# A change to a kernel

A Trainium2 kernel in Tile. Each change is traced through the code before it is run; then its result is given, and at the end why.

## The inputs

From the reference program:

~~~python
D_MODEL = 1024
BATCH = 1
SEQ = 512
DEPTH = 1
CHUNK = 64
MIX_WIDTH = D_MODEL
CONV_W = MIX_WIDTH // 2
LRU_W = MIX_WIDTH - CONV_W
N_CONV_HEADS = 8
N_LRU_HEADS = 8
CONV_HD = CONV_W // N_CONV_HEADS
LRU_HD = LRU_W // N_LRU_HEADS
SHORT_CONV_K = 3
LRU_CONV_K = 4
LRU_C = 8.0
N_IN = 3 * CONV_W + 2 * LRU_W
PEER_HEADS = 8
PEER_TOPK = 16
N_KEYS = 128
N_EXPERTS = N_KEYS * N_KEYS
PEER_DK = 128
PEER_DK_HALF = PEER_DK // 2
PEER_BLOCK = 128
EPS = 1e-6
MIX_WIDTH_2 = D_MODEL
MOBA_WIDTH = MIX_WIDTH_2 // 2
MOBA_HEAD_DIM = 64
MOBA_HEADS = MOBA_WIDTH // MOBA_HEAD_DIM
MOBA_BLOCK = 256
MOBA_TOPK = 3
QUERY_CHUNK = 128
GDN_WIDTH = MIX_WIDTH_2 - MOBA_WIDTH
GDN_HEAD_DIM = 128
GDN_HEADS = GDN_WIDTH // GDN_HEAD_DIM
GDN_CONV = 4
GDN_CHUNK = 64
IN_SPLITS = (MOBA_WIDTH,) * 4 + (GDN_WIDTH,) * 4 + (GDN_HEADS, GDN_HEADS)
IN_WIDTH = sum(IN_SPLITS)
RMS_EPS = 1e-6
NEG_INF = -1e30
_drawn_inputs = setup_inputs
def setup_inputs(seed=0):
    out = dict(first_inputs(seed))
    for name, value in second_inputs(seed + 1).items():
        if name != "x":
            out[name + "_2"] = value
    return out
def setup_inputs(seed=0):
    import zlib
    import numpy as np
    out = dict(_drawn_inputs(seed))
    spreads = {}
    factors = {'norm1_g': 3.989, 'b_r': 8.0, 'b_i': 8.0, 'gn_a': 7.615, 'gn_b': 7.588, 'norm2_g': 5.241}
    for name, (base, spread) in spreads.items():
        noise = np.random.default_rng([zlib.crc32(name.encode()), seed]).standard_normal(out[name].shape)
        drawn = base * np.exp(spread * noise) if base else spread * noise
        out[name] = __import__('jax').numpy.asarray(drawn.astype(out[name].dtype))
    for name, factor in factors.items():
        out[name] = (out[name] * factor).astype(out[name].dtype)
    return out
~~~

## The kernel

This version passes the check below. Parts that the changes do not touch are left out, as marked.

~~~python
import math
from contextlib import ExitStack
import numpy as np
import concourse.bass as bass
import concourse.tile as tile
from concourse import mybir
F32 = mybir.dt.float32
F32R = mybir.dt.float32r
F16 = mybir.dt.float16
I32 = mybir.dt.int32
U32 = mybir.dt.uint32
AF = mybir.ActivationFunctionType
OP = mybir.AluOpType
AX = mybir.AxisListType
PSUM = bass.MemoryType.PSUM
DRAM = bass.MemoryType.DRAM
P = 128
T = 512
D = 1024
KC = 8
NK = 128
HP = 8
TK = 16
TD = 384
GT = 32
NG = TD // GT
GN = 4
NF = 16
LAG = 50
HELD = 3
OG = 8
WRAW = 2
GRATE = 2.8
GRATE2 = 1.3
EPS = 1e-6
BIG = 1e30
GSCALE = 2.0 ** 14
_COLS = {}
# ... lines 39 to 46 left out
NCOLS = _n
_CA = {}
# ... lines 49 to 52 left out
NCA = _n
_CB = {}
# ... lines 55 to 58 left out
NCB = _n
def _shape_constants():
    p = np.arange(P)
    ca = np.zeros((P, NCA), np.float32)
    ca[:, slice(*_CA["ident"])] = np.eye(P)
    ca[:, slice(*_CA["ones"])] = 1.0
    ca[:, slice(*_CA["iota"])] = p[None, :]
    ca[:, _CA["misc"][0]] = EPS
    ca[:, _CA["misc"][0] + 1] = 1.0
# ... lines 68 to 70 left out
    low = p[:, None] >= p[None, :]
    cb[:, slice(*_CB["mnegT"])] = np.where(low.T, 0.0, -BIG)
    cb[:, slice(*_CB["tri"])] = low.T
    k = np.arange(-384, 128)
    rel = (k[None, :] - p[:, None]).astype(np.float32)
    cb[:, slice(*_CB["alibi"])] = np.where(rel <= 0, rel, -BIG)
    for n in range(7):
        b = 1 << n
# ... lines 79 to 85 left out
def _split(k, src, H, L):
    nc = k.nc
    copy = nc.scalar.activation(out=H, in_=src, func=AF.Copy)
    nc.vector.tensor_tensor(out=L, in0=src, in1=H.bitcast(F32), op=OP.subtract)
    return copy
def _mm3(k, ps, lH, lL, rH, rL, start, stop):
    nc = k.nc
    nc.tensor.matmul(out=ps, lhsT=lH, rhs=rH, start=start, stop=False)
    nc.tensor.matmul(out=ps, lhsT=lH, rhs=rL, start=False, stop=False)
    return nc.tensor.matmul(out=ps, lhsT=lL, rhs=rH, start=False, stop=stop)
OHB = 2
PLAN = [(18, 8), (18, 56), (12, 32)]
ORDER = [20, 16, 24, 21, 17, 25, 22, 18, 26, 23, 19, 27, 0, 4, 8, 12, 1, 5, 9, 13, 2, 6, 10, 14, 3, 7, 11, 15, 28, 29, 30, 31]
class _Weights:
    def __init__(self, k, srcs):
        self.k, self.srcs, self.raw, self.parts = k, srcs, [], []
    def get(self):
        k = self.k
        while self.srcs and len(self.raw) < 2:
            self.load()
        while self.raw and len(self.parts) < 2:
            self.split()
        return self.parts.pop(0)
    def first(self):
        self.load()
        self.split()
    def load(self):
        k = self.k
        t = k.wp.tile([P, KC, P], F32, name="wraw", tag="wraw", bufs=WRAW)
        k.nc.sync.dma_start(out=t, in_=self.srcs.pop(0))
        self.raw.append(t)
    def split(self):
        k = self.k
        H = k.wp.tile([P, KC, P], F32R, name="wH", tag="wH", bufs=2)
        L = k.wp.tile([P, KC, P], F32R, name="wL", tag="wL", bufs=2)
        self.last = _split(k, self.raw.pop(0), H, L)
        if self.srcs:
            self.load()
        self.parts.append((H, L))
def _token_sums(k, pps, groups, tag, bufs):
    nc = k.nc
    ps = pps.tile([P, T], F32, name="ps_ts", tag=tag, bufs=bufs)
    for i, sq in enumerate(groups):
        for tb in range(4):
            for m, q in enumerate(sq):
                nc.tensor.matmul(out=ps[:, i * 4 + tb:i * 4 + tb + 1], lhsT=q[:, tb * P:(tb + 1) * P],
                                 rhs=k.ones[:, 0:1], start=m == 0, stop=m == len(sq) - 1)
    return ps[:, 0:4 * len(groups)]
def _rstd(k, out, src, scale):
    k.nc.scalar.activation(out=out, in_=src, func=AF.Sqrt, scale=scale, bias=k.eps)
    k.nc.vector.reciprocal(out=out, in_=out)
def _row_of(k, pool, pps, vals, tag, bufs):
    nc = k.nc
    dg = pool.tile([P, 4, P], F32, name="dg", tag="dg", bufs=2)
    nc.vector.tensor_tensor(out=dg, in0=k.ident.rearrange("p (o n) -> p o n", o=1).broadcast_to([P, 4, P]),
                            in1=vals.rearrange("p (b o) -> p b o", o=1).broadcast_to([P, 4, P]), op=OP.mult)
    ps = pps.tile([P, T], F32, name="ps_row", tag=tag, bufs=bufs)
    nc.tensor.matmul(out=ps, lhsT=k.ones, rhs=dg.rearrange("p a b -> p (a b)"), start=True, stop=True)
    return ps
def _row_by_transposes(k, pps, block, tag, bufs):
    ps = pps.tile([P, 4, P], F32, name="ps_row", tag=tag, bufs=bufs)
    for tb in range(4):
        k.row_end = k.nc.tensor.transpose(ps[:, tb, :], block(tb), k.ident)
    return ps.rearrange("p a b -> p (a b)")
def _log1p_of_exp(k, pool, e, n, name):
    nc = k.nc
    z = pool.tile([P, n], F32, name=name + "_z", bufs=1)
    z2 = pool.tile([P, n], F32, name=name + "_z2", bufs=1)
    p = pool.tile([P, n], F32, name=name + "_p", bufs=1)
# ... lines 155 to 164 left out
def _softplus(k, pool, x, n, name):
    return _softplus_of(k, pool, x, _exp_of_minus_abs(k, pool, x, n, name), n, name)
def _exp_of_minus_abs(k, pool, x, n, name):
    a = pool.tile([P, n], F32, name=name + "_a", bufs=1)
    k.nc.scalar.activation(out=a, in_=x, func=AF.Abs)
    k.nc.scalar.activation(out=a, in_=a, func=AF.Exp, scale=-1.0)
    return a
def _softplus_of(k, pool, x, a, n, name):
    p = _log1p_of_exp(k, pool, a, n, name)
    k.nc.vector.scalar_tensor_tensor(out=p, in0=x, scalar=0.0, in1=p, op0=OP.max, op1=OP.add)
    return p
def _modulation_column(k, w, cb, n):
    o = k.ada[:, n:n + 1]
    k.nc.vector.scalar_tensor_tensor(out=w, in0=w, scalar=1.0, in1=cb, op0=OP.mult, op1=OP.mult, accum_out=o)
    return o
def _phase1(k):
    nc, tc, I = k.nc, k.tc, k.I
    with tc.tile_pool(name="p1", bufs=1, reuse_waits="tile") as p1, \
         tc.tile_pool(name="ps1", bufs=1, space=PSUM, reuse_waits="tile") as pps:
        def tile_(name, tag, bufs, shape=(P, T), dt=F32):
            return p1.tile(list(shape), dt, name=name, tag=tag, bufs=bufs)
        def bank(tag, bufs, shape=(P, T)):
            return pps.tile(list(shape), F32, name="ps_" + tag, tag=tag, bufs=bufs)
        c1 = p1.tile([1, D], F32, name="c1")
        nc.sync.dma_start(out=c1, in_=I["c"].rearrange("(o d) -> o d", o=1))
        xT = p1.tile([P, KC, T], F32, name="xT")
# ... lines 191 to 193 left out
        root = p1.tile([P, 1], F32, name="root")
# ... lines 195 to 197 left out
        cb = p1.tile([P, D], F32, name="cb")
        for h in range(2):
            ps = bank("gp", 2)
            nc.tensor.matmul(out=ps, lhsT=k.ones[0:1, :], rhs=c1[:, h * T:(h + 1) * T], start=True, stop=True)
            nc.scalar.activation(out=cb[:, h * T:(h + 1) * T], in_=ps, func=AF.Copy)
        warm = bank("gp", 2)
        def keep_busy(n):
            for i in range(n):
                nc.tensor.matmul(out=warm[:, 0:3 * P], lhsT=k.ones, rhs=k.busy, start=True, stop=True)
        keep_busy(3)
        def ada(s, dc):
            w = tile_("wada", "wada", 3, (P, D))
            nc.sync.dma_start(out=w, in_=I["wada"][s * 8 + dc])
            return _modulation_column(k, w, cb, s * 8 + dc)
        def ada_group(s, after):
            with tc.issue_after(after.ins):
                for dc in range(KC):
                    ada(s, dc)
            o = k.ada[:, s * 8:s * 8 + 8]
            nc.vector.tensor_tensor(out=o, in0=o, in1=k.col("b_ada", s * 8, 8), op=OP.add)
            return o
        sqs = []
        def add_square(dc, last):
            sq = tile_("sq8", ("th", "gc")[dc // 4], 4)
            nc.scalar.activation(out=sq, in_=xT[:, dc, :], func=AF.Square)
            sqs.append(sq)
            if 0 < dc <= last:
                return nc.vector.tensor_tensor(out=sqs[0], in0=sqs[0], in1=sq, op=OP.add)
        def rms_row(last):
            r = tile_("rms", "rms", 2, (P, 4))
            sums = _token_sums(k, pps, [[q] for q in sqs[0:1] + sqs[last + 1:]], "np", 2)
            if last < KC - 1:
                nc.vector.tensor_copy(out=r, in_=sums[:, 4:8])
                nc.vector.tensor_tensor(out=r, in0=r, in1=sums[:, 0:4], op=OP.add)
                sums = r
            _rstd(k, r, sums, 1.0 / D)
            sqs.clear()
            return _row_by_transposes(k, pps, lambda tb: r[:, tb:tb + 1].broadcast_to([P, P]), "np", 2)
        for dc in range(KC):
            added = add_square(dc, KC - 1)
        G1 = p1.tile([P, 8], F32, name="G1")
        nc.vector.scalar_tensor_tensor(out=G1, in0=k.col("b_ada", 8, 8), scalar=1.0, in1=k.col("norm1_g"),
                                       op0=OP.add, op1=OP.mult)
        row = tile_("rrow", "rrow", 1)
# ... lines 242 to 245 left out
        with tc.issue_after(k.row_end.ins):
            keep_busy(2)
        nc.scalar.activation(out=row, in_=rps, func=AF.Copy)
        hH, hL = k.new_hid()
        A1 = p1.tile([P, 8], F32, name="A1")
        first = [bank(*b) for b in (("zp", 4),) * 4 + (("np", 2), ("gp", 2)) * 2]
        for dc in range(KC):
# ... lines 253 to 255 left out
            A = A1[:, dc:dc + 1]
# ... lines 257 to 274 left out
            with tc.issue_after(scaled.ins):
                H, L = k.weights.get()
# ... lines 277 to 283 left out
        wri = p1.tile([P, 2, 4, P], F32, name="wri")
        nc.sync.dma_start(out=wri, in_=I["wri"])
        def zchunk(m):
            H, L = k.weights.get()
            ps = bank("zp", 4)
            for kc in range(KC):
                _mm3(k, ps, H[:, kc, :], L[:, kc, :], hH[:, kc, :], hL[:, kc, :], kc == 0, kc == KC - 1)
            return ps
        def conv(o, src, n, w, j, bias):
            wc = lambda i: k.col(w, i * 4 + j, 1)
            if bias is not None:
                nc.scalar.activation(out=o, in_=src, func=AF.Identity, scale=wc(n), bias=bias)
            else:
                nc.scalar.activation(out=o, in_=src, func=AF.Copy, scale=wc(n))
            for i in range(n - 1, -1, -1):
                z = n - i
                k.conv_end = nc.vector.scalar_tensor_tensor(out=o[:, z:T], in0=src[:, 0:T - z], scalar=wc(i),
                                                            in1=o[:, z:T], op0=OP.mult, op1=OP.add)
            return o
        xr = first[0:4]
        xc, rr, ii, tt, aa, gc = [], [], [], [], [], []
        for j in range(4):
            with tc.issue_after(k.conv_end.ins) if j else ExitStack():
                xc.append(conv(tile_("xc", "xc", 4), xr[j], 3, "conv_b", j, k.col("conv_b_b", j, 1)))
            gc.append(tile_("gcv", "gc", 4))
            nc.scalar.activation(out=gc[j], in_=first[4 + j], func=AF.Copy)
        with tc.issue_after(k.conv_end.ins):
            kc_ = _softplus_of(k, p1, k.neglam, ke, 4, "lru_k")
        nc.vector.tensor_scalar(out=kc_, in0=kc_, scalar1=8.0, scalar2=None, op0=OP.mult)
        nkc = p1.tile([P, 4], F32, name="nkc")
        nc.vector.tensor_scalar(out=nkc, in0=kc_, scalar1=-1.0, scalar2=None, op0=OP.mult)
        conv_b_end = k.conv_end
        for j in range(4):
            for g, lst, b in ((0, rr, "b_r"), (1, ii, "b_i")):
                ps = bank(("gp", "np")[g], 2)
                nc.tensor.matmul(out=ps, lhsT=wri[:, g, j, :], rhs=xc[j], start=True, stop=True)
                o = tile_("gate", "gate%d" % g, 4)
                gate = nc.scalar.activation(out=o, in_=ps, func=AF.Sigmoid, bias=k.col(b, j, 1))
# ... lines 322 to 347 left out
        def headnorm(ys, gname, m0):
            ps = bank("np", 2, (P, 4, 4, 2))
            ys = list(ys())
            for j, y in enumerate(ys):
                sq = tile_("sq", "sq", 2)
                nc.scalar.activation(out=sq, in_=y, func=AF.Square)
                for tb in range(4):
                    nc.tensor.matmul(out=ps[:, j, tb, :], lhsT=sq[:, tb * P:(tb + 1) * P], rhs=heads2,
                                     start=True, stop=True)
            r = tile_("hnr", "hnr", 2, (P, 4, 4, 2))
            _rstd(k, r, ps, 1.0 / 64)
            for j, y in enumerate(ys):
                rb = tile_("rb", "rb", 2, (P, 4, 2, 64))
                nc.scalar.activation(out=rb, func=AF.Copy,
                                     in_=r[:, j].rearrange("p b (n o) -> p b n o", o=1).broadcast_to([P, 4, 2, 64]))
                row = _row_by_transposes(k, pps, lambda tb: rb[:, tb].rearrange("p n o -> p (n o)"), "gp", 2)
# ... lines 364 to 366 left out
        def branch_b():
            for j in range(4):
                ps = zchunk(16 + j)
                g = tile_("gg", "gg", 4)
                with tc.issue_after(gate.ins):
                    nc.scalar.activation(out=g, in_=ps, func=AF.Gelu_apprx_tanh)
                nc.vector.tensor_tensor(out=hs[j], in0=hs[j], in1=g, op=OP.mult)
                yield hs[j]
        def branch_a():
            for j in range(4):
                ps = zchunk(j)
                nc.vector.tensor_tensor(out=cv[j], in0=cv[j], in1=ps, op=OP.mult)
                yield cv[j]
# ... lines 380 to 382 left out
        A2 = p1.tile([P, 8], F32, name="A2")
        nc.vector.scalar_tensor_tensor(out=A2, in0=sc2, scalar=1.0, in1=k.col("norm2_g"), op0=OP.add, op1=OP.mult)
        xa = []
        for m in range(KC):
            if m % 4 == 0:
                wo = [bank("zp", 4) for j in range(4)]
                for n in range(4):
                    H, L = k.weights.get()
# ... lines 391 to 397 left out
                                           op0=OP.mult, op1=OP.add)
            nc.sync.dma_start(out=k.x1d[m], in_=xT[:, m, :])
            add_square(m, KC - 2)
            xa.append(tile_("xa", ("gate0", "gate1")[m // 4], 4))
            nc.scalar.activation(out=xa[m], in_=xT[:, m, :], func=AF.Copy, scale=A2[:, m:m + 1])
        row = rms_row(KC - 2)
        k.h2H, k.h2L = k.new_hid()
        parts = []
        for dc in range(KC):
            t, sh = xa[dc], sh2[:, dc:dc + 1]
            H = k.h2H[:, dc, :]
            with tc.issue_after(parts[dc - 2].ins) if dc > 1 else ExitStack():
                nc.vector.tensor_tensor(out=t, in0=t, in1=row, op=OP.mult)
            nc.scalar.activation(out=H, in_=t, func=AF.Identity, bias=sh)
            parts.append(nc.vector.scalar_tensor_tensor(out=k.h2L[:, dc, :], in0=t, scalar=sh, in1=H.bitcast(F32),
                                                        op0=OP.add, op1=OP.subtract))
def _top16(k, pool, src, n, vals, idx):
    nc = k.nc
    work = pool.tile([P, NK], F32, name="work", tag="work", bufs=2)[:, 0:n]
    nc.vector.max(out=vals[:, 0:8], in_=src)
    nc.vector.match_replace(out=work, in_to_replace=vals[:, 0:8], in_values=src, imm_value=-3.0e38)
    nc.vector.max_index(out=idx[:, 0:8], in_max=vals[:, 0:8], in_values=src)
    nc.vector.max(out=vals[:, 8:16], in_=work)
    nc.vector.max_index(out=idx[:, 8:16], in_max=vals[:, 8:16], in_values=work)
def _lookup(k, pool, sel, table, out):
    nc = k.nc
    eq = pool.tile([P, TK, P], F16, name="eq", tag="eq", bufs=1)
    for s in range(TK):
        nc.vector.tensor_scalar(out=eq[:, s, :], in0=sel, scalar1=float(s), scalar2=None, op0=OP.is_equal)
    nc.vector.tensor_tensor(out=eq.rearrange("p s (r h) -> p s r h", h=HP),
                            in0=eq.rearrange("p s (r h) -> p s r h", h=HP),
                            in1=table.rearrange("p s (o h) -> p s o h", o=1).broadcast_to([P, TK, TK, HP]), op=OP.mult)
    for n in (8, 4, 2):
        nc.vector.tensor_tensor(out=eq[:, 0:n, :], in0=eq[:, 0:n, :], in1=eq[:, n:2 * n, :], op=OP.add)
    nc.vector.tensor_tensor(out=out, in0=eq[:, 0, :], in1=eq[:, 1, :], op=OP.add)
def _route(k, pool, ts, ti, i1, i2, g):
    nc = k.nc
    cand = pool.tile([P, HP, 112], F32, name="cand", tag="eq", bufs=1)
    s0 = ts[:, :, 0, :].rearrange("p h (a o) -> p h a o", o=1)
    s1 = ts[:, :, 1, :].rearrange("p h (o b) -> p h o b", o=1)
    nc.vector.tensor_tensor(out=cand[:, :, 0:64].rearrange("p h (a b) -> p h a b", b=16),
                            in0=s0[:, :, 0:4, :].broadcast_to([P, HP, 4, 16]),
                            in1=s1.broadcast_to([P, HP, 4, 16]), op=OP.add)
    nc.vector.tensor_tensor(out=cand[:, :, 64:112].rearrange("p h (a b) -> p h a b", b=4),
                            in0=s0[:, :, 4:16, :].broadcast_to([P, HP, 12, 4]),
                            in1=s1[:, :, :, 0:4].broadcast_to([P, HP, 12, 4]), op=OP.add)
    best = pool.tile([P, HP, TK], F32, name="best", tag="best", bufs=1)
    pos = pool.tile([P, HP, TK], U32, name="pos", tag="pos", bufs=1)
    for h in range(HP):
        _top16(k, pool, cand[:, h, :], 112, best[:, h, :], pos[:, h, :])
    def small(name, dt=F32):
        return pool.tile([P, HP, TK], dt, name=name, tag=name, bufs=1)
    posf, ge = small("posf"), small("ge")
    nc.vector.tensor_copy(out=posf, in_=pos)
    nc.vector.tensor_scalar(out=ge, in0=posf, scalar1=64.0, scalar2=None, op0=OP.is_ge)
    fl = []
    for name, op, arg in (("sh4", OP.logical_shift_right, 4), ("sh2", OP.logical_shift_right, 2),
                          ("an15", OP.bitwise_and, 15), ("an3", OP.bitwise_and, 3)):
        u = small("dec_u", U32)
        nc.vector.tensor_scalar(out=u, in0=pos, scalar1=arg, scalar2=None, op0=op)
        f = small(name)
        nc.vector.tensor_copy(out=f, in_=u)
        fl.append(f)
    kh = lambda t: t.rearrange("p (r h) -> p h r", h=HP)
    sel = []
    for a, b, off, name in ((fl[0], fl[1], -12.0, "sel1"), (fl[2], fl[3], 0.0, "sel2")):
        nc.vector.scalar_tensor_tensor(out=b, in0=b, scalar=off, in1=a, op0=OP.add, op1=OP.subtract)
        nc.vector.tensor_tensor(out=b, in0=b, in1=ge, op=OP.mult)
        o = pool.tile([P, P], F16, name=name, tag=name, bufs=1)
        nc.vector.tensor_tensor(out=kh(o), in0=a, in1=b, op=OP.add)
        sel.append(o)
    for c, out in ((0, i1), (1, i2)):
        tab = pool.tile([P, TK, HP], F16, name="tab", tag="tab", bufs=1)
        nc.vector.tensor_copy(out=tab.rearrange("p s h -> p h s"), in_=ti[:, :, c, :])
        _lookup(k, pool, sel[c], tab, out)
    top = best[:, :, 0:1].broadcast_to([P, HP, TK])
    e, sm = small("e"), pool.tile([P, HP], F32, name="esum", tag="esum", bufs=1)
    nc.vector.tensor_tensor(out=e, in0=best, in1=top, op=OP.subtract)
    nc.scalar.activation(out=e, in_=e, func=AF.Exp)
    nc.vector.tensor_reduce(out=sm, in_=e, axis=AX.X, op=OP.add)
    nc.vector.reciprocal(out=sm, in_=sm)
    nc.vector.tensor_tensor(out=kh(g), in0=e, in1=sm.rearrange("p (h o) -> p h o", o=1).broadcast_to([P, HP, TK]),
                            op=OP.mult)
def _peer(k, psum):
    nc, tc, I = k.nc, k.tc, k.I
    sb = ExitStack()
    pa = sb.enter_context(tc.tile_pool(name="pa", bufs=1, reuse_waits="tile"))
    rctx = ExitStack()
    pr = rctx.enter_context(tc.tile_pool(name="pr", bufs=1, side="right", reuse_waits="tile"))
    psS = psum.enter_context(tc.tile_pool(name="psS", bufs=2, space=PSUM, reuse_waits="tile"))
    k.psS = psS
    ring = {}
    gd = [k.dr.tile([NG, P, n, GT], F32, name="gd%d" % n) for n in (NF, NK - NF)]
    h2H, h2L = k.h2H, k.h2L
    sc0 = k.dr.tile([HP, P, 2 * NK], F32, name="sc0")
    ts = [pr.tile([P, HP, 2, TK], F32, name="ts0")]
    ti = [pr.tile([P, HP, 2, TK], U32, name="ti0")]
    def s_chunk(c, after=None):
        H, L = k.weights.get()
        ps = psS.tile([P, TD], F32, name="psS", tag="S")
        for kc in range(KC):
            with tc.issue_after(after.ins) if after and kc == 0 else ExitStack():
                _mm3(k, ps, H[:, kc, :], L[:, kc, :], h2H[:, kc, P:T], h2L[:, kc, P:T], kc == 0, kc == KC - 1)
        r = pa.tile([P, TD], F32, name="ring", tag="ring", bufs=LAG)
        nc.scalar.activation(out=r, in_=ps, func=AF.Gelu)
        ring[c] = r
    def topk(b, h, sc):
        for c in range(2):
            _top16(k, pr, sc[:, c * NK:(c + 1) * NK], NK, ts[b][:, h, c, :], ti[b][:, h, c, :])
    def routed(b):
        i1 = pr.tile([P, P], F32, name="i1", tag="i1", bufs=1)
        i2 = pr.tile([P, P], F32, name="i2", tag="i2", bufs=1)
        g = pr.tile([P, P], F32, name="g", tag="g", bufs=1)
        _route(k, pr, ts[b], ti[b], i1, i2, g)
        return i1, i2, g
    with ExitStack() as bctx:
        pb = bctx.enter_context(tc.tile_pool(name="pb", bufs=1, reuse_waits="tile"))
        psX = bctx.enter_context(tc.tile_pool(name="psX", bufs=6, space=PSUM, reuse_waits="tile"))
        iota = pb.tile([P, NK], F16, name="iota")
        nc.vector.tensor_copy(out=iota, in_=k.iota)
        for b in (1, 2, 3):
            ts.append(pb.tile([P, HP, 2, TK], F32, name="ts%d" % b))
            ti.append(pb.tile([P, HP, 2, TK], U32, name="ti%d" % b))
        def scores(h, q, sk):
            for b in (1, 2, 3, 0):
                ps = psX.tile([P, T], F32, name="ps_sc", tag="x")
                nc.tensor.matmul(out=ps[:, :2 * NK], lhsT=q[:, b * P:(b + 1) * P], rhs=sk,
                                 start=True, stop=True)
                s = pq.tile([P, 2 * NK], F32, name="sc", tag="sc", bufs=3)
                nc.scalar.activation(out=s, in_=ps[:, :2 * NK], func=AF.Copy)
                if b == 0:
                    nc.sync.dma_start(out=sc0[h], in_=s)
                else:
                    topk(b, h, s)
        qctx = ExitStack()
        pq = qctx.enter_context(tc.tile_pool(name="pq", bufs=1, reuse_waits="tile"))
        last = None
        W = [k.weights.get() for h in range(2)]
        qs = [psX.tile([P, T], F32, name="ps_q", tag="x") for h in range(2)]
        for kc in range(KC):
            for (H, L), ps in zip(W, qs):
                _mm3(k, ps, H[:, kc, :], L[:, kc, :], h2H[:, kc, :], h2L[:, kc, :], kc == 0, kc == KC - 1)
        for h in range(HP):
            if h < 2:
                ps = qs[h]
            else:
                H, L = k.weights.get()
                ps = psX.tile([P, T], F32, name="ps_q", tag="x")
                for kc in range(KC):
                    _mm3(k, ps, H[:, kc, :], L[:, kc, :], h2H[:, kc, :], h2L[:, kc, :], kc == 0, kc == KC - 1)
            sk = pq.tile([P, 2 * NK], F32, name="sk", tag="sk", bufs=2)
            nc.sync.dma_start(out=sk, in_=I["sk"][:, h, :])
            q = pq.tile([P, T], F32, name="q", tag="q", bufs=2)
            nc.scalar.activation(out=q, in_=ps, func=AF.Copy)
            if last:
                scores(*last)
            last = h, q, sk
        scores(*last)
        qctx.close()
        po = bctx.enter_context(tc.tile_pool(name="po", bufs=1, reuse_waits="tile"))
        def twice(t):
            return t.rearrange("p (c o) -> p c o", o=1).broadcast_to([P, t.shape[1], 2])
        def route(b):
            ps = psX.tile([P, T], F32, name="ps_t", tag="x")
            for n, t in enumerate(routed(b)):
                nc.tensor.transpose(ps[:, n * P:(n + 1) * P], t, k.ident)
            iT = po.tile([P, 2 * P, 2], F16, name="iT", tag="iT", bufs=2)
            nc.scalar.activation(out=iT, in_=twice(ps[:, 0:2 * P]), func=AF.Copy)
            gs = po.tile([P, P], F32, name="gs", tag="gs", bufs=2)
            nc.vector.tensor_scalar(out=gs, in0=ps[:, 2 * P:3 * P], scalar1=GSCALE, scalar2=None, op0=OP.mult)
            gHL = po.tile([P, 2 * P, 2], F16, name="gHL", tag="gHL", bufs=2)
            nc.vector.tensor_copy(out=gHL[:, 0:P, :], in_=twice(gs))
            nc.vector.tensor_tensor(out=gs, in0=gs, in1=gHL[:, 0:P, 0], op=OP.subtract)
            nc.vector.tensor_copy(out=gHL[:, P:, :], in_=twice(gs))
            return iT, gHL, gs
        def spread(b, iT, gHL, gL):
            def onehots(o, in0, vals, op):
                return nc.vector.tensor_tensor(
                    out=o.rearrange("p t (x o) -> p t x o", o=2), in0=in0, op=op,
                    in1=vals.rearrange("p t (x o) -> p t x o", x=1).broadcast_to([P, o.shape[1], NK // 2, 2]))
            io = iota.rearrange("p (t x o) -> p t x o", t=1, o=2).broadcast_to([P, OG, NK // 2, 2])
            for gq in range(P // GT):
                st = po.tile([P, NK, GT], F32, name="st", tag="st", bufs=2)
                for to in range(0, GT, OG):
                    t0 = gq * GT + to
                    A, E, B0, B1 = (po.tile([P, OG, NK], F16, name=n, tag=n, bufs=OHB if n != "ohE" else 1)
                                    for n in ("ohA", "ohE", "ohB0", "ohB1"))
                    onehots(A, io, iT[:, t0:t0 + OG, :], OP.is_equal)
                    onehots(E, io, iT[:, P + t0:P + t0 + OG, :], OP.is_equal)
                    Ev = E.rearrange("p t (x o) -> p t x o", o=2)
                    last = onehots(B0, Ev, gHL[:, t0:t0 + OG, :], OP.mult)
                    onehots(B1[:, 0:OG // 2, :], Ev[:, 0:OG // 2], gHL[:, P + t0:P + t0 + OG // 2, :], OP.mult)
                    for j in range(OG // 2, OG):
                        nc.scalar.activation(out=B1[:, j, :], in_=E[:, j, :], func=AF.Copy, scale=gL[:, t0 + j:t0 + j + 1])
                    k.after_spread = last
                    for j0 in range(0, OG, 4):
                        ps = psX.tile([P, 4, NK], F32, name="ps_g", tag="x")
                        for j in range(4):
                            for n, B in enumerate((B0, B1)):
                                k.spread_end = nc.tensor.matmul(out=ps[:, j, :], lhsT=A[:, j0 + j, :],
                                                                rhs=B[:, j0 + j, :], start=n == 0, stop=n == 1)
                        o = to + j0
                        nc.scalar.activation(out=st[:, :, o:o + 4], in_=ps.rearrange("p t n -> p n t"),
                                             func=AF.Copy, scale=1.0 / GSCALE)
                for part, cs in zip(gd, (slice(0, NF), slice(NF, NK))):
                    nc.scalar.dma_start(out=part[(b - 1) * (P // GT) + gq], in_=st[:, cs, :])
        r1 = route(1)
        r2 = route(2)
        spread(1, *r1)
        r3 = route(3)
        spread(2, *r2)
        spread(3, *r3)
        for c in range(LAG):
            s_chunk(c, k.spread_end if c >= LAG - HELD else None)
    pc = sb.enter_context(tc.tile_pool(name="pc", bufs=1, reuse_waits="tile"))
    psV = psum.enter_context(tc.tile_pool(name="psV", bufs=1, space=PSUM, reuse_waits="tile"))
    pv = [[psV.tile([P, 512], F32, name="pv%d%d" % (b, h)) for h in range(2)] for b in range(3)]
    uidx = pc.tile([P, P], I32, name="uidx")
    vidx = pc.tile([P, P], I32, name="vidx")
    act0 = pc.tile([P, P], F32, name="act0")
    h2tok = pc.tile([P, D], F32, name="h2tok")
    g0 = pc.tile([P, P], F32, name="g0")
    def tokens_of_block0():
        f = pc.tile([P, KC, P], F32, name="h2f", tag="vraw", bufs=3)
        nc.vector.tensor_tensor(out=f, in0=h2H[:, :, 0:P].bitcast(F32), in1=h2L[:, :, 0:P].bitcast(F32), op=OP.add)
        for hf in range(2):
            ps = psS.tile([P, 4, P], F32, name="ps_h", tag="S")
            for j in range(4):
                nc.tensor.transpose(ps[:, j, :], f[:, hf * 4 + j, :], k.ident)
            nc.scalar.activation(out=h2tok[:, hf * 512:(hf + 1) * 512], in_=ps.rearrange("p a b -> p (a b)"),
                                 func=AF.Copy)
    def gather_route():
        i1, i2, g = routed(0)
        for a, b, o in ((i1, i2, uidx), (i2, i1, vidx)):
            f = pc.tile([P, P], F32, name="fidx", tag="fidx", bufs=1)
            nc.vector.scalar_tensor_tensor(out=f, in0=a, scalar=float(NK), in1=b, op0=OP.mult, op1=OP.add)
            nc.vector.tensor_copy(out=o, in_=f)
        nc.vector.tensor_copy(out=g0, in_=g)
    def gather(n):
        row = k.px.tile([P, D], F32, name="row", tag="row", bufs=4)
        if n < P:
            nc.gpsimd.indirect_dma_start(out=row, out_offset=None, in_=I["uN"],
                                         in_offset=bass.IndirectOffsetOnAxis(ap=uidx[:, n:n + 1], axis=0))
            nc.vector.scalar_tensor_tensor(out=row, in0=row, scalar=1.0, in1=h2tok, op0=OP.mult, op1=OP.mult,
                                           accum_out=act0[:, n:n + 1])
            if n == P - 1:
                nc.scalar.activation(out=act0, in_=act0, func=AF.Gelu)
                nc.vector.tensor_tensor(out=act0, in0=act0, in1=g0, op=OP.mult)
            return
        n -= P
        nc.gpsimd.indirect_dma_start(out=row, out_offset=None, in_=k.vrows,
                                     in_offset=bass.IndirectOffsetOnAxis(ap=vidx[:, n:n + 1], axis=0))
        if n == 0:
            k.acc0 = k.px.tile([P, D], F32, name="acc0")
            nc.vector.tensor_scalar(out=k.acc0, in0=row, scalar1=act0[:, 0:1], scalar2=None, op0=OP.mult)
# ... lines 653 to 655 left out
    def row_tile(name):
        return k.px.tile([P, D], F32, name=name, tag="row", bufs=4)
    gn, n5, due = 0, 0, 0.0
    g4 = None
    for c in range(NK):
        if c % GN == 0:
            g4 = pc.tile([P, NG, GN, GT], F32, name="g4", tag="g4", bufs=2)
            src, c0 = (gd[0], c) if c < NF else (gd[1], c - NF)
            nc.sync.dma_start(out=g4, in_=src[:, :, c0:c0 + GN, :].rearrange("g p n t -> p g n t"))
        vraw = pc.tile([P, D], F32, name="vraw", tag="vraw", bufs=3)
        nc.sync.dma_start(out=vraw, in_=I["vR"][c])
        vH = pc.tile([P, D], F32R, name="vH", tag="vH", bufs=2)
        vL = pc.tile([P, D], F32R, name="vL", tag="vL", bufs=2)
# ... lines 669 to 672 left out
        cH = pc.tile([P, TD], F32R, name="cH", tag="cH", bufs=2)
        cL = pc.tile([P, TD], F32R, name="cL", tag="cL", bufs=2)
        _split(k, r, cH, cL)
        for b in range(3):
            bs = slice(b * P, (b + 1) * P)
            first, last = c == 0, c == NK - 1
            for h in range(2):
                nc.tensor.matmul(out=pv[b][h], lhsT=cH[:, bs], rhs=vH[:, h * 512:(h + 1) * 512],
# ... lines 681 to 684 left out
            for h in range(2):
                nc.tensor.matmul(out=pv[b][h], lhsT=cL[:, bs], rhs=vH[:, h * 512:(h + 1) * 512],
                                 start=False, stop=last)
        if c + LAG < NK:
            s_chunk(c + LAG)
        if c < 4:
            with tc.issue_after(k.after_spread.ins):
                for h in (2 * c, 2 * c + 1):
                    s = pr.tile([P, 2 * NK], F32, name="s0", tag="s0", bufs=2)
                    nc.sync.dma_start(out=s, in_=sc0[h])
                    topk(0, h, s)
        elif c == 4:
# ... lines 697 to 699 left out
            k.px = k.ctx.enter_context(tc.tile_pool(name="px", bufs=1, side="right", reuse_waits="tile"))
        else:
            due += GRATE if c + LAG < NK else GRATE2
            while gn < min(2 * P, due if c < NK - 5 else 2 * P):
                gather(gn)
                gn += 1
# ... lines 706 to 717 left out
    for i in range(4):
        o = k.px.tile([P, 2, T], F32, name="x2T", tag="row", bufs=4)
# ... lines 720 to 723 left out
def _mixer2(k, psum, pv):
    nc, tc, I = k.nc, k.tc, k.I
    ctx, c4 = ExitStack(), ExitStack()
    p4 = c4.enter_context(tc.tile_pool(name="p4", bufs=1, reuse_waits="tile"))
    def tile_(name, tag, bufs, shape=(P, T), dt=F32):
        return p4.tile(list(shape), dt, name=name, tag=tag, bufs=bufs)
    def small(name, n=16):
        return p4.tile([P, n], F32, name=name)
# ... lines 732 to 736 left out
    for b in range(3):
        tok.append([])
        for h in range(2):
            o = tile_("ptok", *(("kT", 4), ("kT", 4), ("vT", 2))[b])
            if h == 0:
                nc.scalar.activation(out=o, in_=pv[b][h], func=AF.Copy)
            else:
                nc.vector.tensor_copy(out=o, in_=pv[b][h])
            tok[-1].append(o)
    cb = p4.tile([P, NCB], F32, name="cb4")
    nc.sync.dma_start(out=cb, in_=I["cb"])
    C = {n: cb[:, slice(*v)] for n, v in _CB.items()}
    wt = p4.tile([P, KC, 8], F32, name="wt")
    nc.sync.dma_start(out=wt, in_=I["wtail"])
    wtH = p4.tile([P, KC, 8], F32R, name="wtH")
    wtL = p4.tile([P, KC, 8], F32R, name="wtL")
    _split(k, wt, wtH, wtL)
    psum.close()
    pps = ctx.enter_context(tc.tile_pool(name="ps4", bufs=1, space=PSUM, reuse_waits="tile"))
    def bank(name, tag, shape=(P, T)):
        return pps.tile(list(shape), F32, name="ps_" + name, tag=tag, bufs={"pp": 2, "ps": 3, "pa": 2, "po": 1}[tag])
    def rstd(out, src, scale):
        _rstd(k, out, src, scale)
    def row_of(vals):
        return _row_by_transposes(k, pps, lambda tb: vals[:, tb:tb + 1].broadcast_to([P, P]), "ps", 3)
    def row_sb(vals, name):
        ps = row_of(vals)
        o = p4.tile([P, T], F32, name=name)
        nc.scalar.activation(out=o, in_=ps, func=AF.Copy)
        return o
    fp = small("fp", 8)
# ... lines 768 to 772 left out
    for dc in range(KC):
        ps = bank("pt", "pa", (P, 4, P))
# ... lines 775 to 777 left out
        nc.vector.scalar_tensor_tensor(out=x, in0=ps.rearrange("p a b -> p (a b)"),
                                       scalar=g2[:, dc:dc + 1], in1=x, op0=OP.mult, op1=OP.add)
        nc.scalar.activation(out=hH[:, dc, :], in_=x, func=AF.Copy, scale=fp[:, dc:dc + 1])
        nc.vector.scalar_tensor_tensor(out=hL[:, dc, :], in0=x, scalar=fp[:, dc:dc + 1],
                                       in1=hH[:, dc, :].bitcast(F32), op0=OP.mult, op1=OP.subtract)
        for n, (eng, scale) in enumerate(((nc.vector, 1.0), (nc.vector, fg[:, dc:dc + 1]))):
            sq = tile_("sq", ("AM", "P1")[n], 2)
            nc.scalar.activation(out=sq, in_=x, func=AF.Square, scale=scale)
# ... lines 786 to 790 left out
        for (H, L), ps in zip(first, kq):
            _mm3(k, ps, H[:, dc, :], L[:, dc, :], hH[:, dc, :], hL[:, dc, :], dc == 0, dc == KC - 1)
    sums = _token_sums(k, pps, [[acc[0]], [acc[1]]], "ps", 3)
# ... lines 794 to 800 left out
    def proj(m, tag="pp"):
        H, L = k.weights.get()
        ps = bank("p", tag)
        for kc in range(KC):
            _mm3(k, ps, H[:, kc, :], L[:, kc, :], hH[:, kc, :], hL[:, kc, :], kc == 0, kc == KC - 1)
        return ps
    ps = bank("gates", "pa")
    for kc in range(KC):
        _mm3(k, ps[0:8, :], wtH[:, kc, :], wtL[:, kc, :], hH[:, kc, :], hL[:, kc, :], kc == 0, kc == KC - 1)
    gt = tile_("gt", "tmp", 3)
    nc.scalar.activation(out=gt[0:8, :], in_=ps[0:8, :], func=AF.Copy)
    kq.append(proj(24, "pa"))
    ps = bank("gatesT", "ps", (P, 4, 8))
    for tb in range(4):
        nc.tensor.matmul(out=ps[:, tb, :], lhsT=gt[0:8, tb * P:(tb + 1) * P], rhs=k.ident[0:8, 0:8],
                         start=True, stop=True)
    gates = p4.tile([P, 4, 8], F32, name="gates")
    nc.vector.tensor_tensor(out=gates, in0=ps, in1=r2.rearrange("p (b o) -> p b o", o=1).broadcast_to([P, 4, 8]),
# ... lines 819 to 827 left out
    ps = bank("gc", "ps", (P, 32))
    nc.tensor.matmul(out=ps[:, 0:16], lhsT=C["tri"], rhs=gg, start=True, stop=True)
    nc.tensor.matmul(out=ps[:, 16:32], lhsT=k.ones, rhs=gg, start=True, stop=True)
    nc.vector.tensor_copy(out=gcum, in_=ps[:, 0:16])
    nc.vector.tensor_tensor(out=glast, in0=ps[:, 16:32], in1=gcum, op=OP.subtract)
    nc.scalar.activation(out=egc, in_=gcum, func=AF.Exp)
    nc.scalar.activation(out=kds, in_=glast, func=AF.Exp)
    def qkv(m, n, tag, bufs):
        ps = kq.pop(0) if kq else proj(m)
        xp = tile_("xp", "xp", 2, (P, 3 + T))
        nc.vector.memset(xp[:, 0:3], 0.0)
        nc.vector.tensor_tensor(out=xp[:, 3:], in0=ps, in1=row2, op=OP.mult)
        o = tile_(tag, tag, bufs)
        wc = lambda i: k.col("conv2", i * 12 + n, 1)
        nc.scalar.activation(out=o, in_=xp[:, 3:3 + T], func=AF.Copy, scale=wc(3))
        for i in (2, 1, 0):
            nc.vector.scalar_tensor_tensor(out=o, in0=xp[:, i:i + T], scalar=wc(i), in1=o, op0=OP.mult, op1=OP.add)
        nc.scalar.activation(out=o, in_=o, func=AF.Silu)
        return o
    for tb in range(4):
        for hf in range(2):
# ... lines 849 to 851 left out
            o = tile_("x3", "pT", 3)
            nc.scalar.activation(out=o, in_=ps.rearrange("p a b -> p (a b)"), func=AF.Copy, scale=r1[:, tb:tb + 1])
            nc.sync.dma_start(out=k.x3d[tb, :, hf * T:(hf + 1) * T], in_=o)
    u_all = p4.tile([P, 4, 4, P], F32, name="u_all")
    glc = p4.tile([P, 4, 4], F32, name="glc")
# ... lines 857 to 860 left out
    def mm4(lhsT, rhs):
        ps = pps.tile([P, 4, P], F32, name="ps_inv", tag="ps", bufs=3)
        for tb in range(4):
            nc.tensor.matmul(out=ps[:, tb, :], lhsT=lhsT[:, tb, :], rhs=rhs[:, tb, :],
                             start=True, stop=True)
        return ps
    def tokmajor(src, tag="ps"):
        ps = bank("tm", tag, (P, 4, P))
        for tb in range(4):
            nc.tensor.transpose(ps[:, tb, :], src[:, tb * P:(tb + 1) * P], k.ident)
        return ps
    def gram(a, b):
        ps = pps.tile([P, 4, P], F32, name="ps_gr", tag="ps", bufs=3)
        for tb in range(4):
            bs = slice(tb * P, (tb + 1) * P)
            nc.tensor.matmul(out=ps[:, tb, :], lhsT=a[:, bs], rhs=b[:, bs], start=True, stop=True)
        return ps
    def delta_inputs(h, ins):
# ... lines 879 to 890 left out
        rkq = p4.tile([P, 8], F32, name="rkq", tag="rkq", bufs=2)
# ... lines 892 to 894 left out
        sc = p4.tile([P, 3, 4], F32, name="ksc", tag="ksc", bufs=2)
# ... lines 896 to 901 left out
    def delta_head(h, kT, q, vT, rk, rq, brk, bek, kdk):
        def bc(t):
            return t.rearrange("p (b o) -> p b o", o=1).broadcast_to([P, 4, P])
        row = row_of(hcols(gcum, h))
# ... lines 906 to 918 left out
        AT = tile_("AT", "AT", 2, (P, 4, P))
# ... lines 920 to 922 left out
        X = tile_("X", "X", 2, (P, 4, P))
        XT = tile_("XT", "XT", 2, (P, 4, P))
        for n in range(7):
            AM = tile_("AM", "AM", 2, (P, 4, P))
# ... lines 927 to 934 left out
            P1 = tile_("P1", "P1", 2, (P, 4, P))
            nc.scalar.activation(out=P1, in_=ps, func=AF.Copy)
            yield
            if n < 6:
                nc.vector.tensor_tensor(out=X, in0=X, in1=mm4(XT, P1), op=OP.subtract)
                nc.scalar.activation(out=XT, in_=tokmajor(flat(X)), func=AF.Copy)
            else:
                nc.vector.tensor_tensor(out=XT, in0=XT, in1=mm4(P1, XT), op=OP.subtract)
# ... lines 943 to 945 left out
        ik = k.px.tile([P, 2, 4, P], F32, name="ik", tag="row", bufs=4)
# ... lines 947 to 951 left out
        ps = tokmajor(kT)
        kv = k.px.tile([P, 2, 4, P], F32, name="kv", tag="acc0", bufs=1)
# ... lines 954 to 959 left out
        ps = tokmajor(vT)
        nc.vector.tensor_tensor(out=vb, in0=ps, in1=bc(hcols(beta, h)), op=OP.mult)
        nc.scalar.activation(out=u_all[:, :, h, :], in_=mm4(XT, vb), func=AF.Copy)
        w = tile_("nwT", "nwT", 4, (P, 4, P))
        nc.scalar.activation(out=w, in_=mm4(kbe, XT), func=AF.Copy, scale=-1.0)
        nwT.append(flat(w))
    azs, yv = [], []
    def recurrence():
        S = tile_("S", "AM", 2, (P, 4, P))
        nc.vector.memset(S, 0.0)
        for tb in range(4):
            cs = slice(tb * P, (tb + 1) * P)
            ps = pps.tile([P, 4, P], F32, name="ps_w", tag="ps", bufs=3)
            for h in range(4):
                nc.tensor.matmul(out=ps[:, h, :], lhsT=nwT[h][:, cs], rhs=S[:, h, :], start=True, stop=True)
            yield
            vn = tile_("vn", "P1", 2, (P, 4, P))
            nc.vector.tensor_tensor(out=vn, in0=u_all[:, tb, :, :], in1=ps, op=OP.add)
            if tb < 3:
                ps = pps.tile([P, 4, P], F32, name="ps_s", tag="ps", bufs=3)
                S2 = tile_("S", "AM", 2, (P, 4, P))
                for h in range(4):
                    nc.tensor.matmul(out=ps[:, h, :], lhsT=kdec[h][:, tb, :], rhs=vn[:, h, :], start=True, stop=True)
                for h in range(4):
                    nc.vector.scalar_tensor_tensor(out=S2[:, h, :], in0=S[:, h, :], scalar=glc[:, h, tb:tb + 1],
# ... lines 985 to 987 left out
            for h in range(4):
                nc.tensor.matmul(out=po[:, h, :], lhsT=qT[h][:, cs], rhs=S[:, h, :], start=True, stop=False)
                nc.tensor.matmul(out=po[:, h, :], lhsT=inT[h][:, tb, :], rhs=vn[:, h, :], start=False, stop=True)
            o = u_all[:, tb, :, :]
            nc.scalar.activation(out=o, in_=po, func=AF.Copy)
            sq = tile_("sq", "tmp", 3, (P, 4, P))
            nc.scalar.activation(out=sq, in_=o, func=AF.Square)
            ss = p4.tile([P, 4], F32, name="ss", tag="ss", bufs=2)
# ... lines 996 to 999 left out
            S = S2
            yield
    def projections(j, st):
# ... lines 1003 to 1010 left out
        av = tile_("av", "av", 2, (P, 4, P))
        nc.scalar.activation(out=av, in_=tokmajor(vT, "pa"), func=AF.Copy)
        yield
        az = tile_("az", "az", 4)
# ... lines 1015 to 1017 left out
        yield
    halves = [slice(0, 64), slice(64, 128)]
    def softmax(j, st):
        aq, ak, av, az, pr = st[j]
        for qb in range(4):
            nk = (qb + 1) * P
            pss = []
            for rows in halves:
                ps = pps.tile([P, T], F32, name="ps_l", tag="pa", bufs=2)
                nc.tensor.matmul(out=ps[:, 0:nk], lhsT=aq[rows, qb * P:(qb + 1) * P], rhs=ak[rows, 0:nk],
                                 start=True, stop=True)
                pss.append(ps)
            for hh, ps in enumerate(pss):
# ... lines 1031 to 1034 left out
                mx = p4.tile([P, 2], F32, name="mx", tag="mx", bufs=10)
# ... lines 1036 to 1042 left out
    def values(j, st):
        aq, ak, av, az, pr = st[j]
        po = pps.tile([P, T], F32, name="ps_ao", tag="po", bufs=1)
        for kb in range(4):
            nq = (4 - kb) * P
            pts = []
            for hh in range(2):
                ps = pps.tile([P, T], F32, name="ps_pT", tag="pa", bufs=2)
# ... lines 1051 to 1056 left out
                else:
                    nc.scalar.activation(out=pT[:, 0:nq], in_=ps[:, 0:nq], func=AF.Copy)
                pts.append(pT)
            yield
            for rows, pT in zip(halves, pts):
                nc.tensor.matmul(out=po[rows, kb * P:T], lhsT=av[:, kb, rows], rhs=pT[:, 0:nq],
                                 start=kb == 0, stop=kb == 3)
            yield
# ... lines 1065 to 1091 left out
    def gates_of_delta():
        for h in range(4):
            z = tile_("dz", ("X", "XT")[h // 2], 2)
            nc.vector.tensor_tensor(out=z, in0=proj(28 + h), in1=row2, op=OP.mult)
            nc.scalar.activation(out=z, in_=z, func=AF.Silu)
            zs.append(z)
            yield
    yd = []
    def gated_norm():
        for h in range(4):
            ps = bank("oT", "ps", (P, 4, P))
            for tb in range(4):
                nc.tensor.transpose(ps[:, tb, :], u_all[:, tb, h, :], k.ident)
            z = zs[h]
            nc.vector.scalar_tensor_tensor(out=z, in0=flat(ps), scalar=k.col("gdn_norm"), in1=z,
                                           op0=OP.mult, op1=OP.mult)
            yd.append(z)
            yield
    def chain(*gens):
        for g in gens:
            yield from g
    def heads(ins):
        gens = [delta_head(*i) for i in ins]
        while gens:
            gens = [g for g in gens if next(g, gens) is not gens]
            yield
    def weave(a, na, b, nb):
        done = 0
        for i in range(na):
            next(a, None)
            while (done + 1) * na <= (i + 1) * nb:
                next(b, None)
                done += 1
# ... lines 1125 to 1128 left out
    A = chain(heads(ins[0]), heads(ins[1]), recurrence())
    B = chain(delta_inputs(2, ins[1]), delta_inputs(3, ins[1]), attention())
# ... lines 1131 to 1135 left out
    yH, yL = k.new_hid()
    for m, y in enumerate(azs + yd):
        _split(k, y, yH[:, m, :], yL[:, m, :])
        yv.append((yH[:, m, :], yL[:, m, :]))
    c4.close()
    p5 = ctx.enter_context(tc.tile_pool(name="p5", bufs=1, reuse_waits="tile"))
    def home(name, shape=(P, D), dt=F32):
        return p5.tile(list(shape), dt, name=name)
    def load(t, src):
        nc.sync.dma_start(out=t, in_=src)
        return t
# ... lines 1147 to 1163 left out
    def products(hf, tb, rq, H, L):
        bs = slice(tb * P, (tb + 1) * P)
        for n in range(2):
            yH, yL = yv[2 * rq + n]
            _mm3(k, acc[hf][tb], yH[:, bs], yL[:, bs], H[:, n, :], L[:, n, :], rq == 0 and n == 0, rq == 3 and n == 1)
    def leave(hf, tb):
        ps = acc[hf][tb]
        nc.scalar.activation(out=sqs[tb % 2], in_=ps, func=AF.Square, accum_out=ss[:, tb, hf:hf + 1])
        cs = slice(hf * T, (hf + 1) * T)
        nc.vector.tensor_tensor(out=mixed[tb][:, cs], in0=ps, in1=post[:, cs], op=OP.mult)
    halves2 = lambda t: t.rearrange("p (k c) -> p k c", c=T)
    for rq in range(4):
        H, L = (halves2(t.rearrange("p a b -> p (a b)")) for t in k.weights.get())
# ... lines 1177 to 1184 left out
    for tb in range(4):
        for rq, (H, L, raw) in enumerate(late):
            products(1, tb, rq, halves2(H), halves2(L))
        leave(1, tb)
# ... lines 1189 to 1191 left out
        for hf in range(2):
            cs = slice(hf * T, (hf + 1) * T)
            o = mixed[tb][:, cs]
            nc.vector.scalar_tensor_tensor(out=o, in0=o, scalar=r, in1=x3[tb][:, cs], op0=OP.mult, op1=OP.add)
            nc.sync.dma_start(out=k.O["out"][tb * P:(tb + 1) * P, cs], in_=o)
    ctx.close()
def build(nc, tc, I, O, upto=9):
    k = _K()
    k.nc, k.tc, k.I, k.O, k.upto = nc, tc, I, O, upto
    with ExitStack() as ctx:
        k.ctx = ctx
        cp = ctx.enter_context(tc.tile_pool(name="const", bufs=1))
        k.wp = ctx.enter_context(tc.tile_pool(name="wp", bufs=1))
        hid = ctx.enter_context(tc.tile_pool(name="hid", bufs=1, side="right"))
        dr = ctx.enter_context(tc.tile_pool(name="dr", bufs=1, space=DRAM))
        k.dr = dr
        k.x3d = dr.tile([4, P, D], F32, name="x3d")
        k.x1d = dr.tile([KC, P, T], F32, name="x1d")
        k.cd = dr.tile([1, D], F32, name="cd")
        ca = cp.tile([P, NCA], F32, name="ca")
        nc.sync.dma_start(out=ca, in_=I["ca"])
        cols = cp.tile([P, NCOLS], F32, name="cols")
        nc.sync.dma_start(out=cols, in_=I["cols"])
        k.vrows = I["vR"].rearrange("a b d -> (a b) d")
        k.ada = cp.tile([P, 48], F32, name="ada")
        k.ident = ca[:, slice(*_CA["ident"])]
        k.ones = ca[:, slice(*_CA["ones"])]
        k.iota = ca[:, slice(*_CA["iota"])]
        k.busy = ca[:, 0:3 * P]
        k.eps = ca[:, _CA["misc"][0]:_CA["misc"][0] + 1]
        k.one = ca[:, _CA["misc"][0] + 1:_CA["misc"][0] + 2]
        k.heads2 = ca[:, _CA["misc"][0] + 2:_CA["misc"][0] + 4]
        def col(name, i=0, n=None):
            a, b = _COLS[name]
            return cols[:, a + i:(b if n is None else a + i + n)]
        k.col = col
        k.neglam = cp.tile([P, 4], F32, name="neglam")
        nc.vector.tensor_scalar(out=k.neglam, in0=col("lam"), scalar1=-1.0, scalar2=None, op0=OP.mult)
        def new_hid():
            return (hid.tile([P, KC, T], F32R, name="hidH", tag="hidH"),
                    hid.tile([P, KC, T], F32R, name="hidL", tag="hidL"))
        k.new_hid = new_hid
        k.weights = _Weights(k, [I["w_in0"][kc] for kc in range(KC)] + [I["w_in"][m] for m in range(12)]
                             + [I["w_out"][m] for m in range(KC)] + [I["w_q"][h] for h in range(HP)]
                             + [I["uT"][c] for c in range(NK)] + [I["w_in2"][m] for m in ORDER]
                             + [I["w_out2"][m] for m in range(4)])
        _phase1(k)
# ... lines 1239 to 1247 left out
def layout(inp):
# ... lines 1249 to 1251 left out
    tiles = lambda w: f(w.reshape(KC, P, -1, P).transpose(2, 1, 0, 3))
# ... lines 1253 to 1269 left out
    z["wri"] = wri
    sk = np.zeros((P, HP, 2 * NK), np.float32)
    for c in range(2):
        sk[c * 64:c * 64 + 64, :, c * NK:(c + 1) * NK] = a["sub_keys"][0, :, c].transpose(2, 0, 1)
    z["sk"] = sk
    eu = a["expert_u"][0]
    ev = a["expert_v"][0]
    z["uN"] = eu
    z["uT"] = f(eu.reshape(NK, NK, KC, P).transpose(1, 3, 2, 0))
    z["vR"] = f(ev.reshape(NK, NK, D).transpose(1, 0, 2))
    cols = np.zeros((P, NCOLS), np.float32)
    def put(name, v):
        cols[:, slice(*_COLS[name])] = v
    put("b_ada", colv(a["b_ada"][0]))
    for n, s in (("norm1_g", "norm1_g"), ("norm2_g", "norm2_g"), ("pre", "norm_pre_w_2"),
# ... lines 1285 to 1300 left out
_INS = ("xT", "c", "wada", "w_in0", "w_in", "w_out", "w_q", "w_in2", "wtail", "w_out2", "wri", "sk", "uN", "uT", "vR",
        "cols", "ca", "cb", "final_g", "post")
def kernel(**inputs):
    import concourse.bacc as bacc
    from concourse.bass_utils import run_bass_kernel_spmd
    z = layout(inputs)
    nc = bacc.Bacc("TRN2", target_bir_lowering=False, num_devices=1)
    I = {n: nc.dram_tensor(n, z[n].shape, mybir.dt.from_np(z[n].dtype), kind="ExternalInput").ap() for n in _INS}
    O = {"out": nc.dram_tensor("out", (T, D), F32, kind="ExternalOutput").ap()}
    with tile.TileContext(nc, schedule_with_timeline_sim=True) as tc:
        build(nc, tc, I, O)
    r = run_bass_kernel_spmd(nc, [z], core_ids=[0])
    return r.results[0]["out"][None]
~~~

## The check

Each version is built for the chip and then run in the instruction-level simulator with its race detector on. The run must end, and the outputs must be finite and agree with the reference within bounds. A version can fail by a data race, a semaphore race, a deadlock, NaN or inf, wrong values, a read of memory that it has not written, or a refusal by the build. The simulator fills memory that was never written with NaN and refuses most reads of bytes that still belong to an earlier tile. Tile gives a tile its slot at its first write; tiles of one tag take their slots in the order in which the code first writes them, while other ready work may be reordered; a deadlock over slots is found when the kernel is built.

## Change 1, to the kernel above

~~~diff
--- before.py
+++ after.py
@@ -521,8 +521,10 @@
         def scores(h, q, sk):
             for b in (1, 2, 3, 0):
                 ps = psX.tile([P, T], F32, name="ps_sc", tag="x")
-                nc.tensor.matmul(out=ps[:, :2 * NK], lhsT=q[:, b * P:(b + 1) * P], rhs=sk,
-                                 start=True, stop=True)
+                for i in range(2):
+                    rows = slice(i * 64, (i + 1) * 64)
+                    nc.tensor.matmul(out=ps[:, i * NK:(i + 1) * NK], lhsT=q[rows, b * P:(b + 1) * P],
+                                     rhs=sk[rows, i * NK:(i + 1) * NK], start=True, stop=True)
                 s = pq.tile([P, 2 * NK], F32, name="sc", tag="sc", bufs=3)
                 nc.scalar.activation(out=s, in_=ps[:, :2 * NK], func=AF.Copy)
                 if b == 0:
~~~

### Trace

1. The diff has one hunk, in `scores` inside `_peer`. The single matmul into `ps[:, :2 * NK]`, with K=128 and N=256, becomes two. For i=0 it uses `q[0:64, ...]`, `sk[0:64, 0:128]` and output `ps[:, 0:128]`. For i=1 it uses `q[64:128, ...]`, `sk[64:128, 128:256]` and output `ps[:, 128:256]`. Touched are the `"x"` tag of psX (6 bufs), q, sk, and the new name `rows`. No tile, tag or DMA is added.

2. Is the arithmetic the same? `layout` allocates `sk = np.zeros((P, HP, 2 * NK))` and writes only `sk[c * 64:c * 64 + 64, :, c * NK:(c + 1) * NK]`. For c=0 that is partitions 0..63, columns 0..127; for c=1 it is partitions 64..127, columns 128..255. The old product added exact zeros from the other half. The new pair contracts only the nonzero blocks, so every score keeps its value.

3. Are the operands legal? lhsT is [64, 128], rhs is [64, 128], and the output is [128, 128]. Both inputs start at partition 0 for i=0 and at 64 for i=1, which are legal row positions. All are F32. The output is 512 B per partition at byte 0 or 512 of a 2048 B bank, so each output stays in one bank. Nothing here calls for a refusal.

4. Are the bytes all written before they are read? q is filled by `nc.scalar.activation(out=q, in_=ps, func=AF.Copy)` over all 128 partitions, and sk by its DMA. The copy into `s` reads columns 0..255, and the two matmuls cover 0..127 and 128..255. No gap remains.

5. Does the second `start=True` damage the first result? It clears the written-bits over the bank's four quadrants, but not the data. The first group is already finished with `stop=True`, and nothing accumulates onto columns 0..127 later. The values are safe from this.

6. What orders the two matmuls against each other? At h=0, b=1, i=0 occupies array rows 0..63 and writes all 128 partitions of the bank of `ps`. i=1 occupies rows 64..127 and writes the same 128 partitions of the same bank. Both are TensorE instructions and neither reads the other's output, so only queue order lies between them. The Trainium skill's PSUM page says that different row tiles cannot access one bank at the same time, that software must synchronise them, and that such a pair in one bank and quadrant raises PSUM_COLLISION.

7. Could queue order be sufficient? The tensor engine page says that matmuls in differing row groups run concurrently, starting about 4 ns apart, though they start and end in program order. With 128 moving columns each, their write streams overlap for almost their whole length. Completion in order therefore does not separate the writes.

8. Do disjoint columns help? The conflict is per bank and quadrant, not per address. Columns 0..127 and 128..255 lie in one 2 KiB bank, and M=128 covers quadrants 0..3 for both writers. Tile gives two TensorE instructions queue order only and leaves row tiles sharing a bank to the author, so it supplies no wait.

9. How do the printed neighbours place half-row products? In `softmax`, `for rows in halves` allocates a fresh `ps_l` tile for each half, so each row tile gets its own bank. In `values`, `po[rows, kb * P:T]` shares a bank, but there `rows` selects output partitions, hence column tiles in different quadrants, while the contraction spans all 128 rows. Neither has the pattern of the new code.

10. Do later trips differ? At b=2, 3 and 0, and up to h=7, each trip draws a fresh slot of `"x"`, and inside each the same pair shares it. That makes 32 pairs. Between trips the i=1 matmul of one and the i=0 matmul of the next use different slots, which is harmless. The reader `nc.scalar.activation(out=s, ...)` depends on both writes through Tile, so TensorE against ScalarE is ordered.

11. Slots: the tag still takes one tile per trip with its reader right after, so no new slot cycle appears. SBUF use does not change.

12. Weighing: values, coverage, legality and slots all hold. The remaining fault is the pair of row tiles (0..63 and 64..127) writing one bank with nothing between them, present on every schedule from the first call of `scores`. The forecast is a report of a PSUM bank conflict by the race detector at the first such pair. The residual chance of a pass is that the detector takes in-order TensorE writes as ordered.

Verdict before the run: it fails with a data race (chance of passing: 10 in 100).

### Result

The version failed with a data race.

~~~text
PsumBankConflict: PSUM bank conflict (core 0): PE WRITE(ps_sc_1703) and the earlier PE WRITE(ps_sc_1703) both use PSUM bank 6, partitions 0-31, and nothing orders them: the earlier instruction is PE instruction #820 and engine PE is only synchronized with PE instructions through #816. PSUM collision: two Tensor Engine matmuls from different row tiles (stationary operands at SBUF partitions 0 and 64, tiling mode 64x128) write the same PSUM bank quadrant (partitions 0-127 and 0-127) without ordering. The PE array runs different row tiles of one tiling mode concurrently; on trn2 this is NRT error 1004 (PSUM_COLLISION) at 4 or more fp32 columns per matmul and silently wrong sums at 1-2 columns.
Prior Instruction I-1704 :  PE Matmult wait:S[Activation_49]>=143 out=[dt.float32@ps_sc_1703_set:[[512, 128], [1, 128]]] in=[dt.float32@sk_1695_set:[[256, 64], [1, 128]], dt.float32@q_1697_set+128:[[512, 64], [1, 128]]] start_tensor_calc=True stop_tensor_calc=True tile_size=(64, 128) tile_position=(0, 0) 
Current Instruction I-1705 :  PE Matmult out=[dt.float32@ps_sc_1703_set+128:[[512, 128], [1, 128]]] in=[dt.float32@sk_1695_set+16512:[[256, 64], [1, 128]], dt.float32@q_1697_set+32896:[[512, 64], [1, 128]]] start_tensor_calc=True stop_tensor_calc=True tile_size=(64, 128) tile_position=(64, 0)  update:S[PE_49]+=2
~~~

## Trying a fix

Step 6 found this fault: I-1704 (tile_position (0, 0)) and I-1705 ((64, 0)) are its i=0 and i=1 matmuls, both writing ps_sc_1703 in bank 6. The earlier write is PE #820, and PE is synchronized only through #816. Each row tile needs its own PSUM tile.

~~~diff
--- before.py
+++ after.py
@@ -521,11 +521,12 @@
         def scores(h, q, sk):
             for b in (1, 2, 3, 0):
-                ps = psX.tile([P, T], F32, name="ps_sc", tag="x")
+                s = pq.tile([P, 2 * NK], F32, name="sc", tag="sc", bufs=3)
                 for i in range(2):
                     rows = slice(i * 64, (i + 1) * 64)
-                    nc.tensor.matmul(out=ps[:, i * NK:(i + 1) * NK], lhsT=q[rows, b * P:(b + 1) * P],
-                                     rhs=sk[rows, i * NK:(i + 1) * NK], start=True, stop=True)
-                s = pq.tile([P, 2 * NK], F32, name="sc", tag="sc", bufs=3)
-                nc.scalar.activation(out=s, in_=ps[:, :2 * NK], func=AF.Copy)
+                    cs = slice(i * NK, (i + 1) * NK)
+                    ps = psX.tile([P, T], F32, name="ps_sc", tag="x")
+                    nc.tensor.matmul(out=ps[:, 0:NK], lhsT=q[rows, b * P:(b + 1) * P],
+                                     rhs=sk[rows, cs], start=True, stop=True)
+                    nc.scalar.activation(out=s[:, cs], in_=ps[:, 0:NK], func=AF.Copy)
                 if b == 0:
                     nc.sync.dma_start(out=sc0[h], in_=s)
~~~

Two live tiles never share a bank, and a reused slot waits for the ScalarE copy that followed its earlier matmul, so no unordered pair remains. The two copies fill all 256 columns of `s`. Tag `x` now serves 64 score tiles instead of 32 in the same 6 slots, each with its own reader, so PSUM stays at 8 banks and no slot cycle appears. The small remaining risk is the changed schedule exposing another fault. Chance of passing: 92 in 100.

The patched version passed the check.

The run confirms that a separate PSUM tile for each row tile removes the conflict; the patched version was not run on a chip. The patch cures the fault and adds no wait between the two row tiles, so they may still overlap. It gives up the one shared tile and the single 256-column copy: each trip now takes two slots of tag `x` and two 128-column copies. The printed lines show no other place to mend.

## Why change 1 failed

The rule comes from the Trainium skill's PSUM page: matmuls of different row tiles of one tiling mode may not write one bank and quadrant unsynchronised, disjoint columns or not, and software has to keep them apart. Before the change, one matmul over all 128 contraction rows wrote `ps`, so there was no second row tile.

A chip would be harmed too: the skill page records error 1004 for such writes at 4 or more fp32 columns, and these have 128.

The trace in hindsight. Steps 6 to 8 decided it, and they hold: same bank, different row tiles, queue order only, disjoint columns no help. Step 9's contrast also holds in the printed lines, and the patched version follows the pattern of `softmax`, a fresh PSUM tile for each half. Recounted, 8 heads by 4 blocks give 32 pairs, hence 64 score tiles in the patched version. Step 2 rested on the printed `z["sk"]` lines of the partly omitted `layout`. The first result settles step 12's doubt whether the detector takes in-order TensorE writes as ordered: it does not across row tiles. The message's `q_1697_set+128` is the column offset `b * P` for b=1, the first block of a call; that the call is the very first is only likely, since the message gives no head.

To carry over. When a matmul is split along its contraction partitions into row tiles of one tiling mode, check that no two of them write one PSUM bank and quadrant without a wait or an explicit drain between them, because disjoint columns and TensorE queue order do not separate them. A PSUM tile for each row tile is the simple way, since two live tiles never share a bank.
